# A change to a kernel

A Trainium2 kernel in raw Bass. Each change is traced through the code before it is run; then its result is given, and at the end why.

## The inputs

From the reference program:

~~~python
D_MODEL = 2048
BATCH = 1
SEQ = 256
DEPTH = 1
ATTN_HEADS = 16
ATTN_HEAD_DIM = 128
ATTN_W = ATTN_HEADS * ATTN_HEAD_DIM
SSM_HEADS = 32
SSM_HEAD_DIM = 64
SSM_W = SSM_HEADS * SSM_HEAD_DIM
MIX_W = ATTN_W + SSM_W
SSM_GROUPS = 8
SSM_HEADS_PER_GROUP = SSM_HEADS // SSM_GROUPS
SSM_STATE = 128
CONV_WIDTH = 5
CONV_DIM = SSM_W + 2 * SSM_GROUPS * SSM_STATE
CHUNK = 128
IN_W = 3 * ATTN_W + SSM_W + CONV_DIM + 2 * SSM_HEADS
DILATED_PATTERNS = ((128, 1), (512, 4), (2048, 16))
BLK = 64
NUM_BUCKETS = 32
MAX_DISTANCE = 1024
NEG_INF = -1e30
D_FF = 4 * D_MODEL
EPS = 1e-6
kernel_name = "hybrid_dilated_attn_ssd_block"
_drawn_inputs = setup_inputs
def setup_inputs(seed: int = 0) -> dict:
    key = jax.random.key(seed)
    ks = jax.random.split(key, 20)
    f32 = jnp.float32
    nrm = lambda k, shape, s: jax.random.normal(k, shape, f32) * s
    dt0 = jnp.exp(jax.random.uniform(ks[8], (DEPTH, 2, SSM_HEADS), f32,
                                     math.log(1e-3), math.log(1e-1)))
    return {
        "x": nrm(ks[0], (BATCH, SEQ, D_MODEL), 1.0),
        "norm_mix_g": 1.0 + nrm(ks[1], (DEPTH, D_MODEL), 0.02),
        "w_in": nrm(ks[2], (DEPTH, D_MODEL, IN_W), D_MODEL ** -0.5),
        "q_norm_g": 1.0 + nrm(ks[3], (DEPTH, ATTN_HEAD_DIM), 0.02),
        "k_norm_g": 1.0 + nrm(ks[4], (DEPTH, ATTN_HEAD_DIM), 0.02),
        "rel_bias": nrm(ks[5], (NUM_BUCKETS, ATTN_HEADS), 0.5),
        "conv_w": nrm(ks[6], (DEPTH, CONV_WIDTH, CONV_DIM), CONV_WIDTH ** -0.5),
        "conv_b": nrm(ks[7], (DEPTH, CONV_DIM), 0.01),
        "dt_bias": dt0 + jnp.log(-jnp.expm1(-dt0)),
        "a_log": jnp.log(jax.random.uniform(ks[9], (DEPTH, 2, SSM_HEADS), f32, 1.0, 16.0)),
        "d_skip": 1.0 + nrm(ks[10], (DEPTH, SSM_HEADS), 0.1),
        "ssd_norm_g": 1.0 + nrm(ks[11], (DEPTH, SSM_W), 0.02),
        "w_out": nrm(ks[12], (DEPTH, MIX_W, D_MODEL), MIX_W ** -0.5),
        "norm_mlp_g": 1.0 + nrm(ks[13], (DEPTH, D_MODEL), 0.02),
        "w_up": nrm(ks[14], (DEPTH, D_MODEL, D_FF), D_MODEL ** -0.5),
        "w_down": nrm(ks[15], (DEPTH, D_FF, D_MODEL), D_FF ** -0.5),
    }
def setup_inputs(seed=0):
    import zlib
    import numpy as np
    out = dict(_drawn_inputs(seed))
    spreads = {}
    factors = {'norm_mix_g': 2.921,
     'q_norm_g': 8.0,
     'k_norm_g': 8.0,
     'conv_b': 5.512,
     'ssd_norm_g': 4.533,
     'norm_mlp_g': 3.404}
    for name, (base, spread) in spreads.items():
        noise = np.random.default_rng([zlib.crc32(name.encode()), seed]).standard_normal(out[name].shape)
        drawn = base * np.exp(spread * noise) if base else spread * noise
        out[name] = __import__('jax').numpy.asarray(drawn.astype(out[name].dtype))
    for name, factor in factors.items():
        out[name] = (out[name] * factor).astype(out[name].dtype)
    return out
~~~

## The kernel

This version passes the check below. Parts that the changes do not touch are left out, as marked.

~~~python
import math
from contextlib import ExitStack
import numpy as np
import concourse.bass as bass
from concourse import mybir
P = 128
SEQ, D_MODEL, D_FF = 256, 2048, 8192
HEADS, HEAD_DIM = 16, 128
SSM_HEADS, SSM_DIM, GROUPS = 32, 64, 8
PER_GROUP = SSM_HEADS // GROUPS
CONV_DIM = 4096
TAPS = 5
IN_W = 12352
BUCKETS = 32
EPS = 1e-6
PATTERNS = ((128, 1), (512, 4), (2048, 16))
TT = SEQ // P
UNIT = 512
KT = 16
CH = 8
KC = KT // CH
RING = 4
DVE_CHUNKS = (3, 7)
POOL_CHUNKS = tuple(j for j in range(CH) if j not in DVE_CHUNKS)
WIN = 3 * CH
LEAD = 3
COL_Q, COL_K, COL_V, COL_Z, COL_X = 0, 2048, 4096, 6144, 8192
COL_B, COL_C, COL_DT = 10240, 11264, 12288
GROUP_SLOT = (0, 12)
CONV_SLOTS = {5: (0,), 6: (1,), 7: (2,), 8: (3,), 9: (4,)}
ROW = 384
def t5_bucket(rel):
    nb = BUCKETS // 2
    max_exact = nb // 2
    n = np.abs(rel)
    nf = np.maximum(n, 1).astype(np.float32)
    large = max_exact + (np.log(nf / np.float32(max_exact)) / np.float32(math.log(1024 / max_exact))
                         * np.float32(nb - max_exact)).astype(np.int32)
    return (rel > 0) * nb + np.where(n < max_exact, n, np.minimum(large, nb - 1))
def bias_constants():
    rel = np.arange(512) - (SEQ - 1)
    table = np.zeros((BUCKETS + 1, 512), np.float32)
    table[t5_bucket(rel), np.arange(512)] = 1.0
    count = sum(((np.abs(rel) <= window // 2) & (rel % step == 0)).astype(int) for window, step in PATTERNS)
    table[BUCKETS] = np.where(count > 0, np.log(np.maximum(count, 1)), -1e30)
    return table
def build(nc, x, norm_mix_g, w_in, q_norm_g, k_norm_g, rel_bias, conv_w, conv_b, dt_bias, a_log,
          d_skip, ssd_norm_g, w_out, norm_mlp_g, w_up, w_down, bias_table, out):
    f32, f32r = mybir.dt.float32, mybir.dt.float32r
    ALU, ACT, AX = mybir.AluOpType, mybir.ActivationFunctionType, mybir.AxisListType
    ds = bass.ds
    ctx = ExitStack()
    w_in_v = w_in[0].rearrange("(t p) n -> p t n", p=P)
    w_out_v = w_out[0].rearrange("(t p) n -> p t n", p=P)
    w_up_v = w_up[0].rearrange("(t p) n -> p t n", p=P)
    w_down_v = w_down[0].rearrange("(t p) n -> p t n", p=P)
    x_v = x[0].rearrange("(t p) (n c) -> p t n c", p=P, c=UNIT)
    out_v = out[0].rearrange("(t p) (n c) -> p t n c", p=P, c=UNIT)
    rel_rows = nc.dram_tensor("rel_rows", [HEADS, 512], f32).ap()
    rel_tiles = nc.dram_tensor("rel_tiles", [P, HEADS, ROW], f32).ap()
    decay_rows = nc.dram_tensor("decay_rows", [64, SEQ], f32).ap()
    with ctx:
        words = (nc.sbuf_usable_end - nc.sbuf_base - 64) // 32 * 8
        ctx.enter_context(nc.sbuf_tensor("arena", [P, words], f32))
        end = nc.sbuf_base
        top = [end - 4 * words]
        def place(name, shape, dt=f32, at=None):
            size = 4 * int(np.prod(shape[1:]))
            offset = top[0] if at is None else at
            if at is None:
                top[0] += (size + 31) // 32 * 32
                assert top[0] <= end, (name, top[0], end)
            return nc.alloc_sbuf_tensor_at(name, shape, dt, offset=offset)
# ... lines 74 to 106 left out
        def at_of(cursor, size):
            offset = cursor[0]
            cursor[0] += size
            return offset
# ... lines 111 to 126 left out
        cbm = place("cbm", [P, 6, P], at=at_of(hi1, 3072))
        mix = [place(f"mix{i}", [P, 6, P], at=at_of(hi1, 3072)) for i in range(PER_GROUP)]
        decay = place("decay", [P, 2, PER_GROUP, SEQ], at=at_of(hi1, 8192))
        zs = place("zs", [P, 4, SEQ], at=at_of(hi1, 4096))
        conv_in = place("conv_in", [P, 2, 4, SEQ + 4], at=at_of(hi1, 8320))
# ... lines 132 to 162 left out
        psum = ctx.enter_context(nc.psum_tensor("psum", [P, 8, UNIT], f32))
        M0, M1 = psum[:, 6, :], psum[:, 7, :]
        def bank_pair(n):
            return psum[:, 2 * n:2 * n + 2, :]
        def tiles(n):
            return bank_pair(n).rearrange("p b (t s) -> p (b t) s", t=2)
        def sem(name):
            return ctx.enter_context(nc.semaphore(name))
# ... lines 171 to 183 left out
        m0_free, m1_free = sem("m0_free"), sem("m1_free")
        xbc_in, conv_step, conv_tanh, xbc_ready = (sem(n) for n in (
            "xbc_in", "conv_step", "conv_tanh", "xbc_ready"))
        decay_in = sem("decay_in")
        args_ready, decays_ready, scaled, mix_ready, y_done = (sem(n) for n in (
            "args_ready", "decays_ready", "scaled", "mix_ready", "y_done"))
        x_transposed, xtok_ready, cb_done, cb_masked = (sem(n) for n in (
            "x_transposed", "xtok_ready", "cb_done", "cb_masked"))
# ... lines 192 to 204 left out
        block = ctx.enter_context(nc.Block())
        def positive(count):
            return not isinstance(count, int) or count > 0
        def wait_low(eng, U, j):
            if j in DVE_CHUNKS:
                eng.wait_ge(lo_dve, len(DVE_CHUNKS) * U + DVE_CHUNKS.index(j) + 1)
            else:
                eng.wait_ge(lo_pool, len(POOL_CHUNKS) * U + POOL_CHUNKS.index(j) + 1)
        MIX_UNITS = 24
        OUT_U = MIX_UNITS
        MLP_U = OUT_U + 8
        @block.sync
        def _(sp):
            def load(U, j, pieces):
                if positive(U):
                    wait_low(sp, U - 1, j)
                at = 0
                for src in pieces:
                    n = src.shape[-1]
                    sp.dma_start(raw[j][:, :, at:at + n], src).then_inc(raw_in[j], 16 * len_of[len(pieces)])
                    at += n
            len_of = {1: 3, 3: 1}
            def in_cols(j, c0, n=UNIT):
                return w_in_v[:, KC * j:KC * (j + 1), ds(c0, n)]
            def ssd_window(w, m):
                for s in range(WIN):
                    r, j = divmod(s, CH)
                    if r < 2:
                        g = 2 * w + r
                        load(3 * w + r, j, [in_cols(j, COL_X + 256 * g, 256), in_cols(j, COL_B + 128 * g, 128),
                                            in_cols(j, COL_C + 128 * g, 128)])
                    else:
                        load(3 * w + r, j, [in_cols(j, COL_Z + UNIT * w)])
                    decay_loads(s, w, m)
            def load_decay(g):
                src = decay_rows.rearrange("(d h) s -> d h s", d=2)[:, ds(PER_GROUP * g, PER_GROUP), :]
                for d in range(2):
                    sp.dma_start(decay[:, d], src[d:d + 1].broadcast_to([P, PER_GROUP, SEQ])).then_inc(decay_in, 16)
            def decay_loads(s, w, m):
                if s == 13 and m is not None:
                    sp.wait_ge(args_ready, 8 * m + 4)
                    load_decay(2 * m + 1)
                if s == 23 and w is not None:
                    if positive(w):
                        sp.wait_ge(args_ready, 8 * w)
                    else:
                        sp.wait_ge(decay_stored, 32)
                    load_decay(2 * w)
            def load_bias(s, g):
                if s in (10, 14, 18, 22):
                    h = (s - 10) // 4
                    sp.wait_ge(logits, 4 * g + h + 1)
                    sp.dma_start(bias_t[h % 2][:, :].rearrange("p (o j) -> p o j", o=1),
                                 rel_tiles[:, ds(4 * g + h, 1), :]).then_inc(bias_in[h % 2], 16)
            def att_window(a, m, g):
                for s in range(WIN):
                    r, j = divmod(s, CH)
                    load(12 + 3 * a + r, j, [in_cols(j, (COL_Q, COL_K, COL_V)[r] + UNIT * a)])
                    if m is not None:
                        decay_loads(s, None, m)
                    if g is not None:
                        load_bias(s, g)
# ... lines 267 to 285 left out
            def mlp_quarter(q):
                for n in range(4):
                    for j in range(CH):
                        load(MLP_U + 8 * q + n, j, [w_up_v[:, KC * j:KC * (j + 1), ds(2048 * q + UNIT * n, UNIT)]])
                for n in range(4):
                    for j in range(CH):
                        load(MLP_U + 8 * q + 4 + n, j, [w_down_v[:, ds(KT * q + KC * j, KC), UNIT * n:UNIT * (n + 1)]])
# ... lines 293 to 325 left out
            def low(U, j):
                i = j % RING
                pool.wait_ge(hi_ready, CH * U + j + 1)
                pool.tensor_tensor(w_lo[i][:, :, :], raw[j][:, :, :], w_hi[i][:, :, :].bitcast(f32),
                                   ALU.subtract).then_inc(lo_pool, 1)
            def unit(U):
                for j in POOL_CHUNKS:
                    low(U, j)
            def qk_root(n):
                pool.wait_ge(qk_ms, n + 1)
                pool.tensor_tensor(qk_s[:, 2, :], qk_s[:, 1, :], halfneg[:, :], ALU.pow).then_inc(qk_rs, 1)
            def att_window(a):
                for s in range(WIN):
                    r, j = divmod(s, CH)
                    if j in POOL_CHUNKS:
                        low(12 + 3 * a + r, j)
                    if s == 11 + LEAD:
                        qk_root(2 * a)
                    if s == 19 + LEAD:
                        qk_root(2 * a + 1)
# ... lines 346 to 355 left out
        def _(act):
# ... lines 357 to 376 left out
            def x_high(R):
                r = R % 8
                act.wait_ge(xg_ready, R + 1)
                act.activation(actT_hi[:, KC * r:KC * r + KC, :], xg[R % 2][:, :, :], ACT.Copy).then_inc(xh_ready, 1)
            def high(U, j):
                act.wait_ge(raw_in[j], 48 * (U + 1))
                if positive(CH * U + j - RING + 1):
                    act.wait_ge(chunk_used, CH * U + j - RING + 1)
                act.activation(w_hi[j % RING][:, :, :], raw[j][:, :, :], ACT.Copy).then_inc(hi_ready, 1)
            def high_ahead(U0, s):
                n, j = divmod(s + LEAD, CH)
                high(U0 + n, j)
            def xbc_copy(G, i):
                act.wait_ge(chunk_used, 24 * G_pair(G, i) + CH * (i + 1))
                if not isinstance(G, int) or G > 1:
                    act.wait_ge(conv_step, 20 * (G - 1))
                act.wait_ge(consts, 8)
                act.activation(conv_in[:, i, :, 2:2 + SEQ], tiles(i), ACT.Copy).then_inc(xbc_in, 1)
            def G_pair(G, i):
                return (G - i) // 2 if isinstance(G, int) else pair_of[0]
            pair_of = [None]
            def z_tanh_of(m):
                act.wait_ge(chunk_used, 24 * (m + 1))
                act.wait_ge(gated, 2 * m + 1)
                act.activation(zs[:, :, :], tiles(2), ACT.Tanh, scale=0.5).then_inc(z_tanh, 1)
            def head_exp(H, h):
                act.wait_ge(args_ready, H + 1)
                act.activation(mix[h][:, :, :], mix[h][:, :, :], ACT.Exp).then_inc(decays_ready, 1)
            def conv_tanh_of(G):
                act.wait_ge(conv_step, 20 * (G + 1))
                act.activation(conv_t[:, :, :], conv[:, :, :], ACT.Tanh).then_inc(conv_tanh, 1)
            def ssd_slot(s, m, more=True):
                for i, o in enumerate(GROUP_SLOT):
                    G, k = 2 * m + i, s - o
                    if k == 1:
                        for h in range(PER_GROUP):
                            head_exp(4 * G + h, h)
                    if k == 3:
                        act.wait_ge(x_transposed, G + 1)
                        act.activation(xtok[:, :, :], M0.rearrange("p (t s) -> p t s", t=2), ACT.Copy)\
                            .then_inc(xtok_ready, 1)
                    if k == 8:
                        act.wait_ge(gated, G + 2)
                        act.activation(gate_sq[:, :, :], gate[:, :, :], ACT.Square).then_inc(gate_squared, 1)
                    if k == 10 and (i == 0 or more):
                        conv_tanh_of(G + 1)
                    if k == 10:
                        act.wait_ge(m1_free, G + 2)
                        act.activation(log_ms[:, :], mean_sq[:, :], ACT.Ln).then_inc(ln_ready, 1)
                        act.wait_ge(ln_ready, G + 1)
                        act.activation(rnorm[:, :], log_ms[:, :], ACT.Exp, scale=-0.5).then_inc(rn_ready, 1)
                    if k == 11:
                        act.wait_ge(normed, G + 1)
                        for c in range(2):
                            ins = act.activation(cat_hi[:, ds(KT + 2 * G + c, 1), :], gate_n[:, c:c + 1, :], ACT.Copy,
                                                 scale=parB[:, ds(96 + 2 * G + c, 1)])
                        ins.then_inc(ssd_hi, 1)
            def qk_square(n, a):
                i = n_parity[0]
                act.wait_ge(chunk_used, 24 * (4 + a) + CH * (i + 1))
                if positive(n):
                    act.wait_ge(qk_ss, n)
                act.activation(sq_tmp[:, :, :], bank_pair(i), ACT.Square).then_inc(qk_sq, 1)
            n_parity = [0]
            def v_copy(a):
                act.wait_ge(chunk_used, 24 * (5 + a))
                act.wait_ge(att_lo, 4 * a + 1)
                act.activation(v_tok[:, :, :], bank_pair(2), ACT.Copy).then_inc(v_copied, 1)
            def att_slot(s, g):
                for h in range(4):
                    H = 4 * g + h
                    if s == 6 + 4 * h:
                        act.wait_ge(neg_max, H + 1)
# ... lines 450 to 466 left out
                    high(0, R)
            act.wait_ge(dtw_in, 16)
            act.activation(dt_hi[:, :, :], dt_raw[:, :, :], ACT.Copy).then_inc(dt_hi_ready, 1)
            act.wait_ge(col_in, 32)
            act.activation(dtcol[:, 2:3], dtcol[:, 1:2], ACT.Exp).then_inc(dt_act, 1)
            for s in range(CH - LEAD, WIN):
                high_ahead(0, s)
                if s == 5:
                    act.wait_ge(rel_copied, 1)
                    act.dma_start(rel_rows, relout[:, :]).then_inc(rel_stored, 16)
                if s == 7:
                    act.wait_ge(dt_step, 2)
                    act.activation(dtv["e"][:, :], dtv["e"][:, :], ACT.Exp, scale=-1.0).then_inc(dt_act, 1)
                if s == 8:
                    act.wait_ge(rel_stored, 16)
                    act.dma_start(rel_tiles.rearrange("p h j -> h p j"),
                                  bass.AP(rel_rows.tensor, P - 1, [[512, HEADS], [-1, P], [1, ROW]]))\
                        .then_inc(rel_stored, 16)
                if s == 11:
                    act.wait_ge(dt_step, 20)
                    act.dma_start(decay_rows[0:32, :].rearrange("h (c s) -> h c s", c=TT),
                                  prefix[0:32, :, 1:P + 1]).then_inc(decay_stored, 16)
                    act.dma_start(decay_rows[32:64, :].rearrange("h (c s) -> h c s", c=TT),
                                  prefix[32:64, :, 0:P]).then_inc(decay_stored, 16)
                if s == 10:
                    xbc_copy(0, 0)
                if s == 18:
                    xbc_copy(1, 1)
                if s == GROUP_SLOT[1] + 10:
                    conv_tanh_of(0)
            def ssd_window(w, m):
                for s in range(WIN):
                    high_ahead(3 * w, s)
                    if s == 2:
                        z_tanh_of(m)
                    ssd_slot(s, m)
                    if s == 10:
                        pair_of[0] = w
                        xbc_copy(2 * w, 0)
                    if s == 18:
                        pair_of[0] = w
                        xbc_copy(2 * w + 1, 1)
            def att_window(a, m, g):
                for s in range(WIN):
                    high_ahead(12 + 3 * a, s)
                    if m is not None:
                        if s == 2:
                            z_tanh_of(m)
                        ssd_slot(s, m, False)
                    if g is not None:
                        if s == 2:
                            v_copy(g)
                        att_slot(s, g)
                    if s == 10:
                        n_parity[0] = 0
                        qk_square(2 * a, a)
                    if s == 18:
# ... lines 524 to 530 left out
            for n in range(8):
                for j in range(CH):
# ... lines 533 to 536 left out
                    att_slot(s, 3)
                    if n > 4 and j == 4:
                        mid_block_act = n - 5
                        for t in range(TT):
                            act.wait_ge(added, 4 + mid_block_act + 1)
                            if positive(TT * mid_block_act + t):
                                act.wait_ge(squared_mid, TT * mid_block_act + t)
                            act.activation(sq_junk[:, :], acc[:, mid_block_act, t, :], ACT.Square,
# ... lines 545 to 554 left out
            def relu(U, n, q):
                act.wait_ge(chunk_used, CH * (U + 1))
                if positive(4 * q + n):
                    act.wait_ge(relu_squared, 4 * q + n)
                act.activation(relu_t[:, :, :], tiles(n), ACT.Relu).then_inc(relu_done, 1)
            def hid_high(n, q):
                act.wait_ge(relu_squared, 4 * q + n + 1)
                act.activation(hid_hi[:, 4 * n:4 * n + 4, :], relu_sq[:, :, :], ACT.Copy).then_inc(hid_hi_s, 1)
            def mlp_quarter(q, start):
                for s in range(start, 8 * CH):
                    n, j = divmod(s, CH)
                    high(MLP_U + 8 * q + n, j)
                    if 1 <= n <= 4 and j == 2:
                        relu(MLP_U + 8 * q + n - 1, n - 1, q)
                    if 1 <= n <= 4 and j == 3:
                        hid_high(n - 1, q)
            mlp_quarter(0, LEAD)
# ... lines 572 to 574 left out
        def _(dve):
# ... lines 576 to 600 left out
            def x_gain(R, g0):
                r = R % 8
                dve.wait_ge(xt_done, R + 1)
                if positive(R - 1):
                    dve.wait_ge(xh_ready, R - 1)
                if positive(R - 1):
                    dve.wait_ge(xl_ready, R - 1)
                gain = parB[:, g0 + KC * r:g0 + KC * r + KC].rearrange("p (t o) -> p t o", o=1)\
                    .broadcast_to([P, KC, SEQ])
                tt_(xg[R % 2][:, :, :], (M0, M1)[R % 2].rearrange("p (t s) -> p t s", t=KC), gain, ALU.mult)\
                    .then_inc(xg_ready, 1)
            def x_low(R):
                r = R % 8
                dve.wait_ge(xh_ready, R + 1)
                tt_(actT_lo[:, KC * r:KC * r + KC, :], xg[R % 2][:, :, :],
                    actT_hi[:, KC * r:KC * r + KC, :].bitcast(f32), ALU.subtract).then_inc(xl_ready, 1)
            def low(U, j):
                i = j % RING
                dve.wait_ge(hi_ready, CH * U + j + 1)
                tt_(w_lo[i][:, :, :], raw[j][:, :, :], w_hi[i][:, :, :].bitcast(f32), ALU.subtract).then_inc(lo_dve, 1)
            def low_ahead(U0, s):
                n, j = divmod(s + LEAD, CH)
                if j in DVE_CHUNKS:
                    low(U0 + n, j)
            def decay_args(G, h):
                H, w, rows = 4 * G + h, mix[h], decay
                dve.wait_ge(decay_in, 32 * (G + 1))
                dve.wait_ge(y_done, H + 1)
                f, b = ds(H, 1), ds(32 + H, 1)
                for k, (d, l, src, col) in enumerate((
                        (0, 0, 0, f), (0, 1, 2, f), (0, 1, 1, f), (1, 0, 0, b), (1, 0, 2, b), (1, 1, 1, b))):
                    ins = ts_(w[:, k, :], rows[:, d, h, P * l:P * l + P], tokp[:, src, col], 0.0, ALU.add, ALU.min)
                ins.then_inc(args_ready, 1)
            def mix_head(G, h):
                H, w = 4 * G + h, mix[h]
                dve.wait_ge(decays_ready, H + 1)
                dve.wait_ge(cb_masked, G + 1)
                for k0, k1, src, col in ((0, 2, 3, H), (2, 3, 4, H), (3, 4, 3, 32 + H), (4, 6, 4, 32 + H)):
                    ins = stt_(w[:, k0:k1, :], w[:, k0:k1, :], tokp[:, src, ds(col, 1)], cbm[:, k0:k1, :],
                               ALU.mult, ALU.mult)
                ins.then_inc(scaled, 1)
                dve.wait_ge(scaled, H + 1)
                tt_(w[:, 0:6:5, :], w[:, 0:3:2, :], w[:, 3:6:2, :], ALU.add).then_inc(mix_ready, 1)
            def convolve(G, i, taps):
                dve.wait_ge(xbc_in, G + 1)
                for k in taps:
                    for c in range(4):
                        tile = 2 * G + c if c < 2 else (16 + G if c == 2 else 24 + G)
                        wt = parA[:, ds(32 * k + tile, 1)] if k < 4 else parB[:, ds(tile, 1)]
                        src = conv_in[:, i, c, k:k + SEQ]
                        if k == 0:
                            ts_(conv[:, c, :], src, wt, parB[:, ds(32 + tile, 1)], ALU.mult, ALU.add)\
                                .then_inc(conv_step, 1)
                        else:
                            dve.wait_ge(conv_step, 20 * G + 4 * (k - 1) + c + 1)
                            stt_(conv[:, c, :], src, wt, conv[:, c, :], ALU.mult, ALU.add).then_inc(conv_step, 1)
            def silu(G):
                dve.wait_ge(conv_tanh, G + 1)
                stt_(xbc[:, :, :], conv_t[:, :, :], 1.0, conv[:, :, :], ALU.add, ALU.mult).then_inc(xbc_ready, 1)
            def mask_cb(G):
                dve.wait_ge(cb_done, G + 1)
                cb = M1.rearrange("p (t l) -> p t l", l=P)
                for k0, k1, b in ((0, 2, 0), (2, 3, 3), (3, 4, 0), (4, 6, 2)):
                    ins = tt_(cbm[:, k0:k1, :], cb[:, b:b + k1 - k0, :], mask[:, k0:k1, :], ALU.mult)
                ins.then_inc(cb_masked, 1)
            def gate_group(G, i):
                dve.wait_ge(y_done, 4 * G + 8)
                for c in range(2):
                    ins = stt_(gate_t[:, c, :], xbc[:, c, :], dskip[:, ds(2 * G + c, 1)],
                               M0[:, SEQ * c:SEQ * (c + 1)], ALU.mult, ALU.add)
                ins.then_inc(m0_free, 1)
                dve.wait_ge(m0_free, G + 2)
                dve.wait_ge(z_ready, pair_of[0] + 1)
                tt_(gate[:, :, :], gate_t[:, :, :], zs[:, 2 * i:2 * i + 2, :], ALU.mult).then_inc(gated, 1)
            pair_of = [None]
            def group_mean(G):
                dve.wait_ge(norm_summed, G + 1)
                ts_(mean_sq[:, :], M1[:, 0:SEQ], 1.0 / (4 * 256), EPS, ALU.mult, ALU.add).then_inc(m1_free, 1)
            def group_norm(G):
                dve.wait_ge(rn_ready, G + 1)
                stt_(newton[:, :], rnorm[:, :], -0.5, rnorm[:, :], ALU.mult, ALU.mult).then_inc(newton_step, 1)
                dve.wait_ge(newton_step, 3 * G + 1)
                dve.wait_ge(m1_free, G + 2)
                tt_(newton[:, :], newton[:, :], mean_sq[:, :], ALU.mult).then_inc(newton_step, 1)
                dve.wait_ge(newton_step, 3 * G + 2)
                stt_(rnorm[:, :], newton[:, :], 1.5, rnorm[:, :], ALU.add, ALU.mult).then_inc(newton_step, 1)
                dve.wait_ge(newton_step, 3 * G + 3)
                rb = rnorm[:, :].rearrange("p (o s) -> p o s", o=1).broadcast_to([P, 2, SEQ])
                tt_(gate_n[:, :, :], gate[:, :, :], rb, ALU.mult).then_inc(normed, 1)
            def group_low(G):
                dve.wait_ge(normed, G + 1)
                dve.wait_ge(ssd_hi, G + 1)
                for c in range(2):
                    k = ds(KT + 2 * G + c, 1)
                    ins = stt_(cat_lo[:, k, :], gate_n[:, c:c + 1, :], parB[:, ds(96 + 2 * G + c, 1)],
                               cat_hi[:, k, :].bitcast(f32), ALU.mult, ALU.subtract)
                ins.then_inc(ssd_lo, 1)
            def z_silu(m):
                dve.wait_ge(z_tanh, m + 1)
                stt_(zs[:, :, :], zs[:, :, :], 1.0, tiles(2), ALU.add, ALU.mult).then_inc(z_ready, 1)
            def ssd_slot(s, m, more=True):
                pair_of[0] = m
                for i, o in enumerate(GROUP_SLOT):
                    G, k = 2 * m + i, s - o
                    if k == 0:
                        silu(G)
                        for h in range(PER_GROUP):
                            decay_args(G, h)
                    if k == 3:
                        mask_cb(G)
                        mix_head(G, 0)
                        mix_head(G, 1)
                    if k == 4:
                        mix_head(G, 2)
                        mix_head(G, 3)
                    if k == 8:
                        gate_group(G, i)
                    if k == 9:
                        group_mean(G)
                    if k == 10:
                        group_norm(G)
                    if k == 11:
                        group_low(G)
                    if k in CONV_SLOTS and (i == 0 or more):
                        convolve(G + 1, 1 - i, CONV_SLOTS[k])
                if s == 2:
                    z_silu(m)
            def qk_sum(n):
                dve.wait_ge(qk_sq, n + 1)
                sq = sq_tmp[:, :, :].rearrange("p t (h e) -> p (t h) e", e=HEAD_DIM)
                dve.tensor_reduce(qk_s[:, 0, :], sq, axis=AX.X, op=ALU.add).then_inc(qk_ss, 1)
                dve.wait_ge(qk_ss, n + 1)
                ts_(qk_s[:, 1, :], qk_s[:, 0, :], 1.0 / HEAD_DIM, EPS, ALU.mult, ALU.add).then_inc(qk_ms, 1)
            def qk_norm(n, i, a):
                dve.wait_ge(qk_rs, n + 1)
                if positive(4 * a):
                    dve.wait_ge(qk_transposed, 4 * a)
                rs = qk_s[:, 2, :].rearrange("p (h o) -> p h o", o=1).broadcast_to([P, 8, HEAD_DIM])
                tt_(qk_n[i][:, :, :].rearrange("p t (h e) -> p (t h) e", e=HEAD_DIM),
                    bank_pair(i).rearrange("p t (h e) -> p (t h) e", e=HEAD_DIM), rs, ALU.mult).then_inc(qk_normed, 1)
            def att_slot(s, g):
                for h in range(4):
                    H = 4 * g + h
                    i = h % 2
                    if s == h + 1:
                        dve.wait_ge(qk_transposed, H + 1)
                        ts_(qkT[:, h, 0, :], (M0, M1)[i][:, 0:SEQ], gqk[:, 0:1], None, ALU.mult)
                        dve.tensor_copy(qkT[:, h, 1, :], (M0, M1)[i][:, SEQ:2 * SEQ]).then_inc(qkT_ready, 1)
                    if s == 5 + 4 * h:
                        dve.wait_ge(scores, H + 1)
                        dve.wait_ge(bias_in[i], 16 * (2 * g + h // 2 + 1))
                        dve.memset(small[:, 40:41], 0.0)
                        for t in range(TT):
                            ins = dve.tensor_tensor_reduce(
# ... lines 755 to 787 left out
            def then_step(ins):
                ins.then_inc(dt_step, 1)
                step[0] += 1
                dve.wait_ge(dt_step, step[0])
# ... lines 792 to 803 left out
                    then_step(stt_(p, p, 1.0 / k, z2, ALU.add, ALU.mult))
                then_step(stt_(p, p, 1.0, z, ALU.add, ALU.mult))
                then_step(ts_(r, v, 0.0, None, ALU.max))
                then_step(stt_(soft_dt, p, 2.0, r, ALU.mult, ALU.add))
                then_step(ts_(a_dt, soft_dt, dtcol[:, 4:5], None, ALU.mult))
            def dt_sums():
                for c in range(TT):
                    then_step(dve.tensor_tensor_scan(prefix[:, c, 1:P + 1], one_row[:, :], a_dt[:, P * c:P * (c + 1)],
                                                     0.0, ALU.mult, ALU.add))
                F, B = slice(0, 32), slice(32, 64)
                for c in range(TT):
                    ts_(dt_rows[F, c, :], prefix[F, c, 1:P + 1], -1.0, None, ALU.mult)
                    ts_(dt_rows[B, c, :], prefix[B, c, 0:P], -1.0, None, ALU.mult)
                    dve.tensor_copy(dt_rows[:, 3 + c, :], soft_dt[:, P * c:P * (c + 1)])
                ts_(dt_rows[F, 2, :], prefix[F, 0, 1:P + 1], -1.0, prefix[F, 0, P:P + 1], ALU.mult, ALU.add)
                then_step(ts_(dt_rows[B, 2, :], prefix[B, 1, 0:P], -1.0, prefix[B, 0, P:P + 1], ALU.mult, ALU.subtract))
            def dt_tokens():
                dve.wait_ge(dt_tok, 1)
                dve.tensor_copy(tokp[:, :, :].rearrange("p a h -> p (a h)"), M1[:, 0:320]).then_inc(m1_free, 1)
            for s in range(CH - LEAD, WIN):
                low_ahead(0, s)
                if s == 6:
                    dt_softplus()
                if s == 8:
                    dt_sums()
                if s == 13:
                    dt_tokens()
                if s - GROUP_SLOT[1] in CONV_SLOTS:
                    if s - GROUP_SLOT[1] == 5:
                        dve.wait_ge(params_ready, 8)
                    convolve(0, 0, CONV_SLOTS[s - GROUP_SLOT[1]])
            dve.wait_ge(pool_masks, 5)
            dve.wait_ge(m1_free, 1)
            dve.wait_ge(params_ready, 8)
            def ssd_window(w, m):
                for s in range(WIN):
                    low_ahead(3 * w, s)
                    ssd_slot(s, m)
            def att_window(a, m, g):
                for s in range(WIN):
                    low_ahead(12 + 3 * a, s)
                    if m is not None:
                        ssd_slot(s, m, False)
                    if g is not None:
                        att_slot(s, g)
                    for i in range(2):
                        if s == 10 + 8 * i:
                            qk_sum(2 * a + i)
                        if s == 12 + 8 * i:
                            qk_norm(2 * a + i, i, a)
            with dve.Fori(1, 4) as w:
                ssd_window(w, w - 1)
            att_window(0, 3, None)
            with dve.Fori(1, 4) as a:
                att_window(a, None, a - 1)
            def out_add(n):
                dve.wait_ge(chunk_used, CH * (OUT_U + n + 1))
                dve.wait_ge(xres_in, 32)
                if n < 4:
                    tt_(xres[:, n], bank_pair((0, 1, 2, 0)[n]), xres[:, n], ALU.add).then_inc(added, 1)
                else:
                    tt_(acc[:, n - 4], bank_pair((1, 2, 0, 1)[n - 4]), xres[:, n - 4], ALU.add).then_inc(added, 1)
            def mid_block(b):
                for R in (8 + 2 * b, 9 + 2 * b):
                    x_gain(R, 80)
                for R in (8 + 2 * b, 9 + 2 * b):
                    x_low(R)
            for n in range(8):
                for j in range(CH):
                    s = CH * n + j
                    low_ahead(OUT_U, s)
                    att_slot(s, 3)
                    if n > 0 and j == 2:
                        out_add(n - 1)
                    if n > 4 and j == 4:
                        mid_block(n - 5)
            out_add(7)
# ... lines 881 to 888 left out
            def relu_square(n, q):
                dve.wait_ge(relu_done, 4 * q + n + 1)
                if positive(4 * q + n):
                    dve.wait_ge(hid_hi_s, 4 * q + n)
                if positive(4 * q + n):
                    dve.wait_ge(hid_lo_s, 4 * q + n)
                tt_(relu_sq[:, :, :], relu_t[:, :, :], relu_t[:, :, :], ALU.mult).then_inc(relu_squared, 1)
            def hid_low(n, q):
                dve.wait_ge(hid_hi_s, 4 * q + n + 1)
                tt_(hid_lo[:, 4 * n:4 * n + 4, :], relu_sq[:, :, :], hid_hi[:, 4 * n:4 * n + 4, :].bitcast(f32),
                    ALU.subtract).then_inc(hid_lo_s, 1)
            def down_add(U, n, q):
                dve.wait_ge(chunk_used, CH * (U + 1))
                if positive(4 * (q - 1) + n + 1):
                    dve.wait_ge(down_added, 4 * (q - 1) + n + 1)
                for t in range(TT):
                    ins = stt_(acc[:, n, t, :], bank_pair(n)[:, t, :], inv_ms[:, 2, t:t + 1], acc[:, n, t, :],
                               ALU.mult, ALU.add)
                ins.then_inc(down_added, 1)
            def mlp_quarter(q):
                for s in range(8 * CH):
                    n, j = divmod(s, CH)
                    if j in DVE_CHUNKS:
                        low(MLP_U + 8 * q + n, j)
                    if 1 <= n <= 4 and j == 2:
                        relu_square(n - 1, q)
                    if 1 <= n <= 4 and j == 3:
                        hid_low(n - 1, q)
                    if n >= 5 and j == 2:
                        down_add(MLP_U + 8 * q + n - 1, n - 5, q)
                down_add(MLP_U + 8 * q + 7, 3, q)
# ... lines 920 to 923 left out
        def _(pe):
            def mm(o, lhsT, rhs, first, last, **kw):
                return pe.matmul(o, lhsT, rhs, start=first, stop=last, **kw)
            pe.sem_inc(y_done, PER_GROUP)
            def chunk_by_weights(U, j, pair, skip=False):
                wait_low(pe, U, j)
                i = j % RING
                res = tiles(pair)
                for kk in range(KC):
                    k = KC * j + kk
                    for c in range(4):
                        cols = slice(P * c, P * c + P)
                        for n, (w, a) in enumerate(((w_hi, actT_lo), (w_lo, actT_hi), (w_hi, actT_hi))):
                            ins = mm(res[:, c, :], w[i][:, kk, cols], a[:, k, :],
                                     k == 0 and n == 0 and c % 2 == 0,
                                     k == KT - 1 and n == 2, skip_group_check=True)
                ins.then_inc(chunk_used, 1)
            def chunk_by_tokens(U, j, pair, hi, lo, k0):
                wait_low(pe, U, j)
                i = j % RING
                for kk in range(KC):
                    k = KC * j + kk
                    for t in range(TT):
                        toks = slice(P * t, P * t + P)
                        for n, (a, w) in enumerate(((lo, w_hi), (hi, w_lo), (hi, w_hi))):
                            ins = mm(bank_pair(pair)[:, t, :], a[:, k0 + k, toks], w[i][:, kk, :],
                                     k == 0 and n == 0, k == KT - 1 and n == 2)
                ins.then_inc(chunk_used, 1)
            def rows_round(R):
                r = R % 8
                bank = (M0, M1)[R % 2]
                if positive(R - 1):
                    pe.wait_ge(xg_ready, R - 1)
                for kk in range(KC):
                    for t in range(TT):
                        k = KC * r + kk
                        src = (x_in[:, t, P * k:P * k + P] if R < 8 else
                               acc[:, k // 4, t, P * (k % 4):P * (k % 4) + P])
                        ins = pe.transpose(bank[:, SEQ * kk + P * t:SEQ * kk + P * t + P], src, ident[:, :])
                ins.then_inc(xt_done, 1)
            def ssd_slot(s, m):
                for i, o in enumerate(GROUP_SLOT):
                    G, k = 2 * m + i, s - o
                    if k == 2:
                        pe.wait_ge(xbc_ready, G + 1)
                        pe.wait_ge(m0_free, G + 1)
                        for t in range(TT):
                            for c in range(2):
                                ins = pe.transpose(M0[:, SEQ * t + P * c:SEQ * t + P * c + P],
                                                   xbc[:, c, P * t:P * t + P], ident[:, :])
                        ins.then_inc(x_transposed, 1)
                        pe.wait_ge(m1_free, G + 1)
                        for t in range(TT):
                            ins = mm(M1[:, SEQ * t:SEQ * (t + 1)], xbc[:, 2, P * t:P * t + P], xbc[:, 3, :], True, True)
                        ins.then_inc(cb_done, 1)
                    if k in (5, 7):
                        pe.wait_ge(xtok_ready, G + 1)
                        pe.wait_ge(mix_ready, 4 * G + k - 3)
                        for t in range(TT):
                            for h in (k - 5, k - 4):
                                ins = mm(M0[64 * (h % 2):64 * (h % 2) + 64, SEQ * (h // 2):SEQ * (h // 2 + 1)],
                                         xtok[:, t, 64 * h:64 * h + 64], mix[h][:, 4 * t:4 * t + 2, :],
                                         t == 0, t == TT - 1)
                                if t == TT - 1:
                                    ins.then_inc(y_done, 1)
                    if k == 9:
                        pe.wait_ge(gate_squared, G + 1)
                        pe.wait_ge(cb_masked, G + 1)
                        for c in range(2):
                            ins = mm(M1[:, 0:SEQ], ones[:, :], gate_sq[:, c, :], c == 0, c == 1)
                        ins.then_inc(norm_summed, 1)
            def att_slot(s, g):
                for h in range(4):
                    H = 4 * g + h
                    if s == h:
                        pe.wait_ge(qk_normed, 2 * g + 2)
                        if h == 0:
                            pe.wait_ge(m0_free, 9)
                            pe.wait_ge(logits, 4 * g + 2)
                        if h == 1:
                            pe.wait_ge(m1_free, 9)
                            pe.wait_ge(att_lo, 4 * g + 1)
                        if h > 1:
                            pe.wait_ge(qkT_ready, H - 1)
                        for n in range(2):
                            for t in range(TT):
                                ins = pe.transpose((M0, M1)[h % 2][:, SEQ * n + P * t:SEQ * n + P * t + P],
                                                   qk_n[n][:, t, P * h:P * h + P], ident[:, :])
# ... lines 1012 to 1047 left out
            def dt_unit():
                pe.wait_ge(xg_ready, 8)
                pe.wait_ge(dt_lo_ready, 1)
                for k in range(KT):
                    for n, (w, a) in enumerate(((dt_hi, actT_lo), (dt_lo, actT_hi), (dt_hi, actT_hi))):
                        ins = mm(M0[0:64, 0:SEQ], w[:, k, :], a[:, k, :], k == 0 and n == 0, k == KT - 1 and n == 2)
                ins.then_inc(dt_done, 1)
            for s in range(WIN):
# ... lines 1056 to 1073 left out
            def ssd_window(w, m):
                for s in range(WIN):
                    r, j = divmod(s, CH)
                    if j == 0:
                        if r < 2:
                            pe.wait_ge(xbc_in, 2 * (w - 1) + r + 1)
                        else:
                            pe.wait_ge(z_ready, w)
                    chunk_by_weights(3 * w + r, j, r)
                    ssd_slot(s, m)
# ... lines 1084 to 1103 left out
            for n in range(8):
                pair = (0, 1, 2, 0, 1, 2, 0, 1)[n]
                for j in range(CH):
                    s = CH * n + j
                    if j == 0:
# ... lines 1109 to 1112 left out
                        else:
                            pe.wait_ge(added, n - 2)
                    if n == 0 and j == 0:
                        pe.wait_ge(ssd_lo, 8)
                    if n == 4:
                        pe.wait_ge(att_lo, 2 * j + 3)
                    chunk_by_tokens(OUT_U + n, j, pair, cat_hi, cat_lo, KT * (1 - n // 4))
                    att_slot(s, 3)
                    if n > 4 and j == 3:
                        pe.wait_ge(added, n)
                        pe.wait_ge(logits, 18)
# ... lines 1124 to 1128 left out
            def mlp_quarter(q, first):
                for n in range(4):
                    for j in range(CH):
                        if j == 0:
# ... lines 1133 to 1137 left out
                            else:
                                if positive(4 * (q - 1) + n + 1):
                                    pe.wait_ge(down_added, 4 * (q - 1) + n + 1)
                        if first and n == 0:
                            pe.wait_ge(xl_ready, 8 + j + 1)
                        chunk_by_weights(MLP_U + 8 * q + n, j, n)
                for n in range(4):
                    for j in range(CH):
                        if j == 0:
                            pe.wait_ge(relu_done, 4 * q + n + 1)
                        if n == 0 and j % 2 == 0:
                            pe.wait_ge(hid_lo_s, 4 * q + j // 2 + 1)
                        chunk_by_tokens(MLP_U + 8 * q + 4 + n, j, n, hid_hi, hid_lo, 0)
# ... lines 1151 to 1153 left out
DT_STEPS = 21
_INS = ["x", "norm_mix_g", "w_in", "q_norm_g", "k_norm_g", "rel_bias", "conv_w", "conv_b", "dt_bias", "a_log",
        "d_skip", "ssd_norm_g", "w_out", "norm_mlp_g", "w_up", "w_down"]
def kernel(**inputs):
# ... lines 1158 to 1161 left out
    for name in _INS:
        a = np.ascontiguousarray(inputs[name])
        arrays[f"in_{name}"] = a
        args.append(nc.dram_tensor(f"in_{name}", a.shape, mybir.dt.from_np(a.dtype), kind="ExternalInput").ap())
    table = bias_constants()
    arrays["bias_table"] = table
    args.append(nc.dram_tensor("bias_table", table.shape, mybir.dt.float32, kind="ExternalInput").ap())
    out = nc.dram_tensor("out", (1, SEQ, D_MODEL), mybir.dt.float32, kind="ExternalOutput").ap()
# ... lines 1170 to 1173 left out
~~~

## The check

Each version is built for the chip and then run in the instruction-level simulator with its race detector on. The run must end, and the outputs must be finite and agree with the reference within bounds. A version can fail by a data race, a semaphore race, a deadlock, NaN or inf, wrong values, a read of memory that it has not written, or a refusal by the build. The simulator fills memory that was never written with NaN and refuses most reads of bytes that still belong to an earlier tile.

## Change 1, to the kernel above

~~~diff
--- before.py
+++ after.py
@@ -27,7 +27,7 @@
 COL_Q, COL_K, COL_V, COL_Z, COL_X = 0, 2048, 4096, 6144, 8192
 COL_B, COL_C, COL_DT = 10240, 11264, 12288
 GROUP_SLOT = (0, 12)
-CONV_SLOTS = {5: (0,), 6: (1,), 7: (2,), 8: (3,), 9: (4,)}
+CONV_SLOTS = {0: (0, 1), 1: (2,), 6: (3,), 7: (4,)}
 ROW = 384
 def t5_bucket(rel):
     nb = BUCKETS // 2
@@ -408,17 +408,17 @@
             def ssd_slot(s, m, more=True):
                 for i, o in enumerate(GROUP_SLOT):
                     G, k = 2 * m + i, s - o
-                    if k == 1:
-                        for h in range(PER_GROUP):
+                    if k in (0, 1):
+                        for h in (2 * k, 2 * k + 1):
                             head_exp(4 * G + h, h)
-                    if k == 3:
+                    if k == 2:
                         act.wait_ge(x_transposed, G + 1)
                         act.activation(xtok[:, :, :], M0.rearrange("p (t s) -> p t s", t=2), ACT.Copy)\
                             .then_inc(xtok_ready, 1)
                     if k == 8:
                         act.wait_ge(gated, G + 2)
                         act.activation(gate_sq[:, :, :], gate[:, :, :], ACT.Square).then_inc(gate_squared, 1)
-                    if k == 10 and (i == 0 or more):
+                    if k == 8 and (i == 0 or more):
                         conv_tanh_of(G + 1)
                     if k == 10:
                         act.wait_ge(m1_free, G + 2)
@@ -492,7 +492,7 @@
                     xbc_copy(0, 0)
                 if s == 18:
                     xbc_copy(1, 1)
-                if s == GROUP_SLOT[1] + 10:
+                if s == GROUP_SLOT[1] + 8:
                     conv_tanh_of(0)
             def ssd_window(w, m):
                 for s in range(WIN):
@@ -643,6 +643,8 @@
                 tt_(w[:, 0:6:5, :], w[:, 0:3:2, :], w[:, 3:6:2, :], ALU.add).then_inc(mix_ready, 1)
             def convolve(G, i, taps):
                 dve.wait_ge(xbc_in, G + 1)
+                if 0 in taps and positive(G):
+                    dve.wait_ge(xbc_ready, G)
                 for k in taps:
                     for c in range(4):
                         tile = 2 * G + c if c < 2 else (16 + G if c == 2 else 24 + G)
@@ -698,21 +700,19 @@
             def z_silu(m):
                 dve.wait_ge(z_tanh, m + 1)
                 stt_(zs[:, :, :], zs[:, :, :], 1.0, tiles(2), ALU.add, ALU.mult).then_inc(z_ready, 1)
+            def next_group(G, k):
+                if k == 9:
+                    silu(G)
+                if 8 <= k < 12:
+                    decay_args(G, k - 8)
             def ssd_slot(s, m, more=True):
                 pair_of[0] = m
                 for i, o in enumerate(GROUP_SLOT):
                     G, k = 2 * m + i, s - o
-                    if k == 0:
-                        silu(G)
-                        for h in range(PER_GROUP):
-                            decay_args(G, h)
-                    if k == 3:
+                    if k == 2:
                         mask_cb(G)
-                        mix_head(G, 0)
-                        mix_head(G, 1)
-                    if k == 4:
-                        mix_head(G, 2)
-                        mix_head(G, 3)
+                    if 2 <= k < 6:
+                        mix_head(G, k - 2)
                     if k == 8:
                         gate_group(G, i)
                     if k == 9:
@@ -723,6 +723,8 @@
                         group_low(G)
                     if k in CONV_SLOTS and (i == 0 or more):
                         convolve(G + 1, 1 - i, CONV_SLOTS[k])
+                    if i == 0 or more:
+                        next_group(G + 1, k)
                 if s == 2:
                     z_silu(m)
             def qk_sum(n):
@@ -829,9 +831,10 @@
                 if s == 13:
                     dt_tokens()
                 if s - GROUP_SLOT[1] in CONV_SLOTS:
-                    if s - GROUP_SLOT[1] == 5:
+                    if s - GROUP_SLOT[1] == 0:
                         dve.wait_ge(params_ready, 8)
                     convolve(0, 0, CONV_SLOTS[s - GROUP_SLOT[1]])
+                next_group(0, s - GROUP_SLOT[1])
             dve.wait_ge(pool_masks, 5)
             dve.wait_ge(m1_free, 1)
             dve.wait_ge(params_ready, 8)
@@ -964,7 +967,7 @@
             def ssd_slot(s, m):
                 for i, o in enumerate(GROUP_SLOT):
                     G, k = 2 * m + i, s - o
-                    if k == 2:
+                    if k == 1:
                         pe.wait_ge(xbc_ready, G + 1)
                         pe.wait_ge(m0_free, G + 1)
                         for t in range(TT):
@@ -976,11 +979,11 @@
                         for t in range(TT):
                             ins = mm(M1[:, SEQ * t:SEQ * (t + 1)], xbc[:, 2, P * t:P * t + P], xbc[:, 3, :], True, True)
                         ins.then_inc(cb_done, 1)
-                    if k in (5, 7):
+                    if k in (4, 6):
                         pe.wait_ge(xtok_ready, G + 1)
-                        pe.wait_ge(mix_ready, 4 * G + k - 3)
+                        pe.wait_ge(mix_ready, 4 * G + k - 2)
                         for t in range(TT):
-                            for h in (k - 5, k - 4):
+                            for h in (k - 4, k - 3):
                                 ins = mm(M0[64 * (h % 2):64 * (h % 2) + 64, SEQ * (h // 2):SEQ * (h // 2 + 1)],
                                          xtok[:, t, 64 * h:64 * h + 64], mix[h][:, 4 * t:4 * t + 2, :],
                                          t == 0, t == TT - 1)
~~~

### Trace

1. The hunks in order.
 - CONV_SLOTS: conv taps move to k=0 (0,1), k=1 (2), k=6 (3), k=7 (4); touches conv, conv_in, conv_step.
 - ACT ssd_slot: head_exp for heads 0,1 at k=0 and 2,3 at k=1; xtok copy from M0 at k=2; conv_tanh_of(G+1) at k=8.
 - ACT window 0: conv_tanh_of(0) at s=20.
 - DVE convolve: new wait xbc_ready >= G before tap 0.
 - DVE next_group: silu(G+1) at k=9, decay_args(G+1, k-8) at k=8..11; mask_cb at k=2; mix_head one per slot, k=2..5.
 - DVE window 0: params_ready wait at s=12, next_group(0, s-12).
 - PE: transposes and CB at k=1, y matmuls at k=4 and 6, wait mix_ready 4G+k-2, heads k-4 and k-3.

2. Coverage of `CONV_SLOTS = {0: (0, 1), 1: (2,), 6: (3,), 7: (4,)}`. Taps 0 to 4 each appear once, four increments each, 20 per group. Tap 1 waits 20G+c+1 and tap 4 waits 20G+12+c+1, each the count of the previous tap's same c. The chain holds.

3. Is conv_in full at the new earlier tap 0? Window w, m=w-1. At s=0, convolve(2m+1, 1) waits xbc_in 2m+2, the copy ACT makes at s=18 of the window before. At s=12, convolve(2w, 0) waits xbc_in 2w+1, made by ACT at s=10 of this window. That copy waits `chunk_used` 24w+8 (PE s=7) and conv_step 20(2w-1), meaning groups 0..2m, finished at DVE s=19 of the window before. The s=18 copy needs 40w, meaning groups through 2m+1, finished at DVE s=7. For w=1: counts 20 and 40. No slot waits on a later one.

4. Is conv overwritten while still read? Tap 0 of group G now comes three slots after silu(G-1). `dve.wait_ge(xbc_ready, G)` means silu(G-1) is complete; silu itself waited conv_tanh G, so ACT's read of conv is over too. For G=2m+1 the silu ran at s=21 of the window before, for G=2w at s=9. With G=0 nothing came before. conv_t: ACT's tanh of G waits conv_step 20(G+1), whose tap 0 waited for silu(G-1), its last reader.

5. Is xbc overwritten too early by silu(G+1) at k=9? Readers of group G: PE transposes and CB at k=1, gate_group at k=8. mask_cb at k=2 waits `cb_done` G+1, incremented by PE after the transposes, and MATMULs complete in program order by the Trainium skill on TensorE. gate_group is ahead on the same queue, and `dve.wait_ge(m0_free, G + 2)` confirms its completion before silu. Safe.

6. Does decay_args at k=8..11 damage mix? mix[h] of group G is read by PE at k=4 or 6. The wait is y_done 4(G+1)+h+1; with the initial 4 from `pe.sem_inc(y_done, PER_GROUP)`, it means head h of group G is finished. For G+1=1, h=0: y_done 5. Group 0 waits 1..4, met by that initial increment.

7. Can decay_in be reached at the new slots, or is there a cycle? decay_args(2m+1, 0) at DVE s=8 needs 32(2m+2), loaded by sync at its s=13. Sync's loads to s=13 need the lows of this window's chunks 0..5; chunk 3 is done at DVE s=0, chunk 5 on Pool after ACT's s=2, which needs chunk_used for chunk 1. The load's own wait, args_ready 8m+4, covers groups to 2m, now done by s=23 of the window before. decay_args(2w, 0) at DVE s=20 needs 32(2w+1), loaded at sync s=23. That requires low of chunk 15 (DVE s=12) and args_ready 8w, groups to 2m+1, done at DVE s=8..11. So neither closes a loop.

8. Are the decay rows overwritten too early? Each load waits for all four args of the group before it, so both the buffer and decay_in have one load in play at a time; the DVE waits for the full total of both DMAs. The last: att_window(0,3) has `decay_loads(s, None, m)` loading group 7 after args_ready 28, reached in window 3. Group 8 is skipped by `if i == 0 or more`, on ACT, DVE conv and next_group alike.

9. Window 0. decay_args(0, 0) runs at s=20; decay_in 32 needs decay_stored 32, which ACT issues at s=11 after dt_step 20 from DVE s=8. The sync call for window 0 is left out; its body gives s==23 with w=0. ACT's conv_tanh_of(0) at s=20 needs conv_step 20, reached at DVE s=19 (k=7); silu(0) at s=21 follows.

10. Is tokp complete when decay_args(0, 0) reads it? It is written by DVE at s=13 with m1_free, and the DVE's m1_free wait stands only after the loop, so the new read runs before that wait. The Trainium skill on VectorE warns that a same-engine read after write needs a semaphore. At s=13 dt_tokens precedes tap 2; tap 3 at s=18 waits conv_step 9..12, increments of tap 2, which is issued after the copy on a strict FIFO engine. Those waits therefore also cover the copy, and further instructions intervene. Closed by `dve.wait_ge(conv_step, 20 * G + 4 * (k - 1) + c + 1)`. The masks wait at pool_masks 5 is not needed by decay_args or silu; mask_cb still follows it.

11. params_ready 8 is now waited at s=12 instead of s=17. Its producer is left out; neither ACT's nor DVE's printed window-0 slots increment it. Aliases of mix and xbc in window 0 are also unprinted; prefix, relout and dt_rows are finished by s=20 through decay_stored, ACT's rel_stored wait and dt_tok. Nothing printed shows a conflict.

12. ACT and mix. head_exp(2m+1, 0..3) at s=12,13 finds args from s=8..11; for group 2m at s=0,1 they come from s=20..23 of the window before. mix_head waits decays_ready H+1 and cb_masked. PE k=4 waits mix_ready 4G+2 and uses heads 0,1, made at DVE k=2,3; k=6 waits 4G+4 and uses 2,3, made at k=4,5. Indices agree.

13. PSUM. PE k=1 writes M0 after m0_free G+1 (gate of G-1, k=8) and M1 after m1_free G+1 (mean of G-1, k=9). ACT reads M0 after x_transposed; PE's y writes wait xtok_ready. M1 is read by mask_cb, and the norm matmul waits cb_masked. No bank has two engines unordered. DVE s=2 waits for PE s=1, which needs only chunks to 1, whose lows were made slots earlier; ACT s=8 waits for the gate at DVE s=8, which needs PE s=6. No cycle.

14. cbm: mask_cb(G) writes after mix_head(G-1) on the same queue, whose last read is covered by its `scaled` wait. xtok is rewritten after x_transposed G+1, behind PE's y matmuls of G-1.

15. No fault found. The riskiest new access is decay_args(0, 0) in window 0 reading tokp ahead of the m1_free wait, closed by tap 3's conv_step waits; the early decay_in wait closes through sync's need for chunk 5 only. Remaining doubt lies in the unprinted params_ready producer and window-0 aliases. The forecast is a pass.

Verdict before the run: it passes the check (chance of passing: 85 in 100).

### Result

The version passed the check.

## Why change 1 passed

A near version failed with a data race:

~~~text
RaceCondition: Single-core race (core 0)
WRITE(conv_112) without proper synchronization with prior op READ(conv_112) which is DVE instruction #93, but this WRITE is only synchronized with DVE instructions through #86.
Prior Instruction I-3934 : DVE TensorScalarPtr wait:S[conv_tanh]>=1 out=[dt.float32@xbc_114_set:[[1024, 128], [1, 1024]]] in=[dt.float32@conv_t_113_set:[[1024, 128], [1, 1024]], 1, dt.float32@conv_112_set:[[1024, 128], [1, 1024]]] op0=AluOpType.add reverse0=False op1=AluOpType.mult reverse1=False apply_transpose=False is_tensor_scalar_addr=False is_scalar_tensor_tensor=True is_tensor_tensor_scan=False negate_second_output=False  update:S[xbc_ready]++1
[cut]
~~~

From that version to this one:

~~~diff
--- before.py
+++ after.py
@@ -644,4 +644,6 @@
             def convolve(G, i, taps):
                 dve.wait_ge(xbc_in, G + 1)
+                if 0 in taps and positive(G):
+                    dve.wait_ge(xbc_ready, G)
                 for k in taps:
                     for c in range(4):
~~~

The easiest place to break is `conv`, which every group reuses. `silu(G)` now runs at k == 9 of the slot before. `convolve(G + 1, ...)` writes tap 0 three slots later, at k == 0, ahead of `mask_cb(G)`. In the old order tap 0 stood at k == 5, after `dve.wait_ge(cb_done, G + 1)`. The PE raises `cb_done` only after `pe.wait_ge(xbc_ready, G + 1)`, so that wait proved `silu(G)` complete.

Now `if 0 in taps and positive(G): dve.wait_ge(xbc_ready, G)` proves it: tap 0 of group 1 waits for the increment of `silu(0)`. The near version differs only by these two lines. Its message names I-3934, waiting `conv_tanh` >= 1 and updating `xbc_ready`, which is `silu(0)`, DVE instruction #93. The later write of `conv` is synchronized only through #86. The writing instruction is cut, and is likely tap 0 of group 1.

By the printed lines group 1 is the bare case: between `silu(0)` and tap 0 of group 1 the DVE has only `decay_args`, one `low` and waits on other engines' work or, with `dve.wait_ge(m1_free, 1)` and `dve.wait_ge(params_ready, 8)`, on DVE work older than the silu. Later groups also meet `newton_step` waits on DVE work issued after the silu. The deciding rule is the message's: queue order alone does not order the DVE's write behind its own earlier read.

The trace in hindsight. The forecast was right. Step 4 decided it: it named the `conv` overwrite and closed it with `dve.wait_ge(xbc_ready, G)`, with the right slots (s=21 and s=9). Step 15 is false in "sync's need for chunk 5 only": the s=8 wait needs the lows of chunks 0..5, and the equally early wait at s=20 needs chunk 15, as step 7 itself counted. Step 15 also ranked `tokp` as the riskiest access, while the near run broke at `conv`. The recounts in steps 2 to 14 hold. Step 9 inferred window 0's sync call, and step 11 rested on the unprinted `params_ready` producer and aliases; the pass settles both for the checker. The near version's effect on a chip is not run.

To carry over. When a reordering moves the first write of a reused buffer ahead of another wait, check whether that wait was what proved the buffer's last same-engine read complete, and test the first group separately, because later groups may be covered by waits it lacks.
